# A change to a kernel

A Trainium2 kernel in raw Bass. Each change is traced through the code before it is run; then its result is given, and at the end why.

## The inputs

From the reference program:

~~~python
D_MODEL = 1024
BATCH = 1
SEQ = 256
DEPTH = 2
HGRN_HEADS = 4
HGRN_HEAD_DIM = 128
HGRN_WIDTH = HGRN_HEADS * HGRN_HEAD_DIM
HGRN_CHUNK = 64
SB_HEADS = 8
SB_HEAD_DIM = 64
SB_WIDTH = SB_HEADS * SB_HEAD_DIM
SB_BLOCK = 128
FFN_DIM = 3584
N_EXPERTS = 8
TOP_K = 2
RMS_EPS = 1e-6
IN_WIDTH = 4 * HGRN_WIDTH + 3 * SB_WIDTH + 2 * D_MODEL
GRID_W = 64
CTX_LEN = 256
HEAD_DIM = 64
MIX_WIDTH = D_MODEL
GROUP_WIDTH = MIX_WIDTH // 2
N_Q_HEADS = GROUP_WIDTH // HEAD_DIM
N_KV_HEADS = N_Q_HEADS // 4
KV_WIDTH = N_KV_HEADS * HEAD_DIM
HYENA_WIDTH = GROUP_WIDTH
HYENA_ORDER = 2
HYENA_SHORT_CONV = 3
HYENA_EMB = 33
HYENA_HIDDEN = 64
HYENA_DECAY_TARGET = 1e-2
HYENA_SHORT_DECAY_PCT = 0.3
HYENA_LONG_DECAY_PCT = 1.5
Q_BLOCK = 128
WINDOW = 128
NA_ROWS = 8
NA_COLS = 16
ROPE_THETA = 10000.0
EPS = 1e-6
NEG_INF = -1e30
N_EVEN = (DEPTH + 1) // 2
N_ODD = DEPTH // 2
EVEN_SPLITS = (GROUP_WIDTH, KV_WIDTH, KV_WIDTH, (HYENA_ORDER + 1) * HYENA_WIDTH, GROUP_WIDTH, HYENA_WIDTH)
def setup_inputs(seed=0):
    out = dict(first_inputs(seed))
    for name, value in second_inputs(seed + 1).items():
        if name != "x":
            out[name + "_2"] = value
    return out
def setup_inputs(seed=0):
    import zlib
    import numpy as np
    out = dict(_drawn_inputs(seed))
    spreads = {}
    factors = {'hgrn_lb_logits': 2.962,
     'hgrn_out_norm': 2.982,
     'glob_q_norm_2': 8.0,
     'glob_k_norm_2': 8.0,
     'hy_conv_b_2': 2.693,
     'win_q_norm_2': 8.0,
     'win_k_norm_2': 8.0,
     'win_sink_2': 8.0,
     'nat_q_norm_2': 8.0,
     'nat_k_norm_2': 8.0,
     'nat_rpb_2': 38.292}
    for name, (base, spread) in spreads.items():
        noise = np.random.default_rng([zlib.crc32(name.encode()), seed]).standard_normal(out[name].shape)
        drawn = base * np.exp(spread * noise) if base else spread * noise
        out[name] = jnp.asarray(drawn.astype(out[name].dtype))
    for name, factor in factors.items():
        out[name] = (out[name] * factor).astype(out[name].dtype)
    return out
~~~

## The kernel

This version passes the check below. Parts that the changes do not touch are left out, as marked.

~~~python
from contextlib import ExitStack
import numpy as np
# ... lines 3 to 8 stand in the diff
ALU = mybir.AluOpType
AX = mybir.AxisListType
P = 128
D = 1024
KD = D // P
S = 256
F = 3584
# ... lines 16 to 21 stand in the diff
IN1 = 22
IN2 = 13
ADA = 12
OUTP = 4
FSTEP = F // 256
FFN = 3 * FSTEP
LAYER1 = IN1 + OUTP + OUTP
BLOCK1 = LAYER1 + FFN + LAYER1 + E * FFN
# ... lines 30 to 33 left out
C_Q, C_K, C_V, C_HU, C_G, C_HG = 0, 4, 5, 6, 18, 22
# ... lines 35 to 43 left out
def constants():
# ... lines 45 to 48 left out
    c[:, K_1024:K_1024 + P] = 1.0 / D
# ... lines 50 to 90 left out
def two_blocks(nc, panels, x_in, ctx_in, consts_in, small_in, dft_in, decay_in, pos_in, w1_in, w2_in, w3_in,
               skip_in, rpb_in, out):
    stack = ExitStack()
    with stack:
        def sb(name, words, parts=P, dt=F32):
            return stack.enter_context(nc.sbuf_tensor(name, [parts, words], dt))
        sems = {}
        def sem(name):
            if name not in sems:
                sems[name] = stack.enter_context(nc.semaphore(name))
            return sems[name]
        seen = {}
        def nth(eng, name, k=1):
            key = (eng.engine, name)
            seen[key] = seen.get(key, 0) + k
            return seen[key]
# ... lines 107 to 115 stand in the diff
        rstd = sb("rstd", 512)
        ada = sb("ada", 48)
        ada_a = sb("ada_a", 16)
        cond = sb("cond", 16)
        lbs = sb("lbs", 32)
        stat = sb("stat", 16)
# ... lines 122 to 127 stand in the diff
        c3 = cT[:, :].rearrange("p (k n) -> p k n", k=KD)
        ones1 = cst[:, K_ONE:K_ONE + 1]
        eps1 = cst[:, K_EPS:K_EPS + 1]
        def K(at, n=P):
            return cst[:, at:at + n]
        def bank(b, n=1):
            return ps[:, b:b + n, :].rearrange("p b n -> p (b n)")
        def slot(p, a, b):
            s = p % RING
            return ring[:, s * PW + a:s * PW + b]
# ... lines 138 to 142 left out
        def attention_units(layer):
            us = []
            def gqa(c, half, qt, stream, kind):
                r = slice(half * 64, half * 64 + 64)
                first = 0 if stream == 0 else 2
                us.append(dict(
# ... lines 149 to 151 left out
                    v=lambda n: proj[:, C_V * 512 + (first + n) * P + half * 64:][:, 0:64],
# ... lines 153 to 155 left out
                    y=yT[r, c * 512 + stream * S + qt * P:][:, 0:P]))
            def neighbour(h, qt):
                half, c = h % 2, h // 2
                r = slice(half * 64, half * 64 + 64)
                us.append(dict(
# ... lines 161 to 165 left out
                    y=yT[r, (4 + c) * 512 + qt * P:][:, 0:P]))
# ... lines 167 to 183 left out
        def probs(i):
            return arena[:, 6144 + (i % 3) * 520:][:, 0:520]
        def probsT(i):
# ... lines 187 to 202 stand in the diff
                sp.dma_start(ring[:, s * PW:(s + 1) * PW], panels[bass.ds(p, 1), :, :].rearrange("a p n -> p (a n)")) \
                  .then_inc(LANDED[s], 16)
            sp.dma_start(xT[:, :], x_in).then_inc(sem("inputs_landed"), 16)
            sp.dma_start(sml[:, :], small_in).then_inc(sem("inputs_landed"), 16)
            sp.dma_start(cst[:, :], consts_in).then_inc(sem("inputs_landed"), 16)
            for s in range(RING):
                load(s, s)
            sp.dma_start(cT[:, :], ctx_in).then_inc(sem("context_landed"), 16)
            full = PANELS // RING
            with sp.Fori(1, full) as r:
                for s in range(RING):
                    sp.wait_ge(DONE, r * RING + (s - RING + 1))
                    load(r * RING + s, s)
            for p in range(full * RING, PANELS):
                sp.wait_ge(DONE, p - RING + 1)
                load(p, p % RING)
        @block.tensor
        def _(pe):
            at = [0]
            def mm(o, w, m, start, stop, skip=False):
                return nc.tensor.matmul(o, w, m, start=start, stop=stop, skip_group_check=skip)
            def landed(p, rounds=0):
                pe.wait_ge(LANDED[p % RING], 16 * (p // RING + 1) + rounds * 16)
            def take():
                p = at[0]
                at[0] += 1
                landed(p)
                return p
            def panel_T(p, b, n, rhs):
                for m in range(2):
                    o = bank(b)[:, m * 256:m * 256 + n] if n <= 256 else bank(b + m)
                    for k in range(KD):
                        last = mm(o, slot(p, k * 256 + m * P, k * 256 + (m + 1) * P), rhs(k), k == 0, k == KD - 1)
                return last
            def norm(streams=1):
                pe.wait_ge(sem("squares_ready"), nth(pe, "squares_ready"))
                for s in range(streams):
                    for k in range(KD):
                        last = mm(bank(0)[:, s * S:(s + 1) * S], K(K_1024), h3[:, k, s * S:(s + 1) * S],
                                  k == 0, k == KD - 1)
                last.then_inc(sem("mean_square_ready"), 1)
            def project1():
                pe.wait_ge(sem("h_ready"), nth(pe, "h_ready", KD))
                for p in range(IN1):
# ... lines 247 to 250 left out
                    if p < 18:
                        last = panel_T(q, p % 8, S, lambda k: h3[:, k, 0:S])
                    else:
                        for tb in range(2):
                            for k in range(KD):
                                last = mm(bank(p % 8)[:, tb * S:(tb + 1) * S], h3[:, k, tb * P:(tb + 1) * P],
                                          slot(q, k * 256, (k + 1) * 256), k == 0, k == KD - 1)
                    last.then_inc(DONE, 1)
# ... lines 259 to 299 left out
            def stick():
                pe.wait_ge(sem("hgrn_done"), nth(pe, "hgrn_done"))
                for g in range(2):
                    L = arena[:, g * 3072:g * 3072 + 1536]
                    W = arena[:, g * 3072 + 1536:(g + 1) * 3072]
# ... lines 305 to 323 left out
                    for i in range(4):
# ... lines 325 to 327 left out
                        w = W[:, i * 384:(i + 1) * 384]
# ... lines 329 to 331 left out
            def mix_out():
                pe.wait_ge(sem("o_a_ready"), nth(pe, "o_a_ready"))
                pe.wait_ge(sem("o_b_ready"), nth(pe, "o_b_ready", 2))
                for j in range(2):
                    for br in range(2):
                        q = take()
                        for m in range(4):
                            o = bank(4 * j + 2 * br + m // 2)[:, (m % 2) * S:(m % 2 + 1) * S]
                            for k in range(4):
                                last = mm(o, slot(q, k * 512 + m * P, k * 512 + (m + 1) * P),
                                          y3[:, 4 * br + k, 0:S], k == 0, k == 3)
                        last.then_inc(DONE, 1)
                pe.wait_ge(sem("mixed_ready"), nth(pe, "mixed_ready", 2))
                for j in range(OUTP):
                    panel_T(take(), j, S, lambda k: h3[:, k, 0:S]).then_inc(DONE, 1)
            def ffn(p0, e=0):
                hb = [arena[:, 1024:1536], arena[:, 1536:2048]]
                def up(p, f, r):
                    for j in range(2):
                        landed(p + j, r)
                        panel_T(p + j, 2 * j + f % 2, S, lambda k: h3[:, k, 0:S]).then_inc(DONE, 1)
                def down(p, f, r, count):
                    landed(p, r)
                    pe.wait_ge(sem("hidden_ready"), count)
                    for k in range(2):
                        for m in range(KD):
                            last = mm(bank(4 + m // 2)[:, (m % 2) * S:(m % 2 + 1) * S],
# ... lines 359 to 365 stand in the diff
                for b in range(4):
# ... lines 367 to 378 stand in the diff
                    for k in range(KD):
                        last = mm(bank(1)[:, tb * 8:tb * 8 + 8], h3[:, k, tb * P:(tb + 1) * P],
                                  sml[:, S_ROUT + k * 8:S_ROUT + k * 8 + 8], k == 0, k == KD - 1)
                last.then_inc(sem("logits_ready"), 1)
                for j in range(4):
# ... lines 384 to 386 left out
                    for c in range(4):
                        last = nc.tensor.transpose(bank(j)[:, c * P:(c + 1) * P],
                                                   h3[:, half * 4 + c, tb * P:(tb + 1) * P], K(K_ID))
# ... lines 390 to 405 left out
                last.then_inc(sem("slot_weights_ready"), 1)
# ... lines 407 to 409 left out
            def scatter(e, count):
                for j in range(4):
                    if j >= 2:
                        pe.wait_ge(sem("rows_added"), count + (j - 1))
                    for m in range(2):
                        c = 2 * j + m
                        last = mm(bank(6 + j % 2)[:, m * S:(m + 1) * S], yS[:, c * P:(c + 1) * P],
                                  G[:, bass.ds(e * S, S)], True, True)
# ... lines 418 to 444 stand in the diff
                        for tb in range(2):
                            last = mm(bank(2 + half)[:, c * P:(c + 1) * P],
                                      hN[:, tb * D + (half * 4 + c) * P:][:, 0:P],
                                      SEL[:, bass.ds(e * S + tb * P, P)], tb == 0, tb == 1)
# ... lines 449 to 476 stand in the diff
                project1()
                hgrn()
                stick()
                mix_out()
# ... lines 481 to 489 stand in the diff
                    many = pe.value_load(crowded[0:1, 0:1], min_val=0, max_val=1)
                    with pe.If(many == 1):
                        with pe.Fori(0, E) as e:
                            ffn(at[0], e)
                    with pe.Else():
                        with pe.Fori(0, E) as e:
                            compact_expert(at[0], e)
                        pe.wait_ge(sem("rows_copied"), E + 1)
                        scatter(E, 4 * E)
                    at[0] += E * FFN
            norm()
            def hyena_filters():
                h1 = proj[0:64, 2304:2560]
                h2 = proj[0:64, 2560:2816]
                pe.wait_ge(sem("filter_tables_landed"), nth(pe, "filter_tables_landed", 16 * 7))
# ... lines 505 to 531 left out
            def adaln():
                if at[0] == BLOCK1:
# ... lines 534 to 536 left out
                for p in range(ADA):
                    q = take()
                    for k in range(KD):
                        last = mm(bank(1 + p // 2)[0:2, (p % 2) * 256:(p % 2 + 1) * 256], cond[:, 2 * k:2 * k + 2],
                                  slot(q, k * 256, (k + 1) * 256), k == 0, k == KD - 1)
                    last.then_inc(DONE, 1)
# ... lines 543 to 547 left out
            def project2(layer):
                pe.wait_ge(sem("h_mod_ready"), nth(pe, "h_mod_ready", 2 * KD))
                for p in range(IN2):
# ... lines 551 to 556 left out
                    if layer == 1 and p in (7, 8):
                        for tb in range(4):
                            for k in range(KD):
                                last = mm(bank(b, 2)[:, tb * S:(tb + 1) * S], h3[:, k, tb * P:(tb + 1) * P],
                                          slot(q, k * 256, (k + 1) * 256), k == 0, k == KD - 1)
                    elif p == 2:
                        for k in range(KD):
                            mm(bank(b), slot(q, k * 256, k * 256 + P), h3[:, k, :], k == 0, k == KD - 1)
                        for tb in range(4):
                            for k in range(KD):
                                last = mm(bank(b + 1)[:, tb * P:(tb + 1) * P], h3[:, k, tb * P:(tb + 1) * P],
                                          slot(q, k * 256 + P, (k + 1) * 256), k == 0, k == KD - 1)
                    else:
                        for m in range(2):
                            for k in range(KD):
                                last = mm(bank(b + m)[:, 0:n], slot(q, k * 256 + m * P, k * 256 + (m + 1) * P),
                                          h3[:, k, 0:n], k == 0, k == KD - 1)
                    last.then_inc(DONE, 1)
# ... lines 575 to 673 left out
            def out2(layer):
                n = 512 if layer == 0 else S
                pe.wait_ge(sem("y2_ready"), nth(pe, "y2_ready"))
                for j in range(OUTP):
# ... lines 678 to 682 left out
                    last.then_inc(DONE, 1)
# ... lines 684 to 695 left out
        def _(act):
# ... lines 697 to 701 left out
            def f(o, i, fn, **kw):
                return nc.scalar.activation(o, i, fn, **kw)
            panel = [0]
            def multiplied(k):
                panel[0] += k
                act.wait_ge(DONE, panel[0])
            def norm(first=False, streams=1):
                if first:
# ... lines 710 to 712 left out
                if streams == 2:
                    act.wait_ge(sem("context_landed"), 16)
                    step(f(h3[:, :, 0:S], x3, ACT.Square))
                    f(h3[:, :, S:512], c3, ACT.Square).then_inc(sem("squares_ready"), 1)
                else:
                    f(h3[:, :, 0:S], x3, ACT.Square).then_inc(sem("squares_ready"), 1)
# ... lines 719 to 721 left out
            def project1():
                for p in range(0, IN1, 2):
                    multiplied(1)
                    o = proj[:, p * 512:(p + 1) * 512]
                    f(o, bank(p % 8), ACT.Copy, scale=0.125 if p * 2 in (SQ, SQ + 2) else 1.0) \
                        .then_inc(sem("proj_even_copied"), 1)
                    panel[0] += 1
            def hgrn(layer):
# ... lines 730 to 734 left out
                step(f(q, proj[:, HQ * S:(HQ + 4) * S], ACT.Silu))
                f(proj[:, HOG * S:(HOG + 4) * S], proj[:, HOG * S:(HOG + 4) * S], ACT.Silu) \
# ... lines 737 to 757 left out
                f(arena[:, 8192:8704], bank(4), ACT.Copy).then_inc(sem("cross_copied"), 1)
# ... lines 759 to 763 left out
            def stick():
                for g in range(2):
                    L = arena[:, g * 3072:g * 3072 + 1536]
                    W = arena[:, g * 3072 + 1536:(g + 1) * 3072]
# ... lines 768 to 772 left out
                    f(W, W, ACT.Exp).then_inc(sem("stick_exp_ready"), 1)
                    act.wait_ge(sem("stick_o_ready"), nth(act, "stick_o_ready"))
                    for c in range(2):
                        ins = f(y3[:, 4 + 2 * g + c, 0:S], bank(4 + g)[:, c * S:(c + 1) * S], ACT.Copy)
# ... lines 777 to 779 left out
            def ffn(p0, e=0):
                sg = [arena[:, 0:512], arena[:, 512:1024]]
                def silu(p, f_, more):
                    act.wait_ge(DONE, more + (p + 1))
                    f(sg[f_ % 2], bank(f_ % 2), ACT.Silu).then_inc(sem("gate_silu_ready"), 1)
                silu(p0, 0, e * FFN)
                with act.Fori(0, FSTEP // 2 - 1) as i:
# ... lines 787 to 812 stand in the diff
                norm(first=layer == 0)
                project1()
                hgrn(layer)
                stick()
# ... lines 817 to 823 stand in the diff
                    for tb in range(2):
                        ins = f(rt[:, 16 + 8 * tb:24 + 8 * tb], rt[:, 8 * tb:8 * tb + 8], ACT.Exp,
                                bias=rt[:, 34 + tb:35 + tb])
# ... lines 827 to 839 stand in the diff
                    f(G[:, S:], bank(4, 4), ACT.Copy).then_inc(sem("slot_weights_copied"), 1)
                    act.wait_ge(sem("crowded_ready"), nth(act, "crowded_ready"))
                    many = act.value_load(crowded[0:1, 0:1], min_val=0, max_val=1)
                    with act.If(many == 1):
                        with act.Fori(0, E) as e:
                            ffn(panel[0], e)
                    with act.Else():
                        with act.Fori(0, E) as e:
                            compact_expert(panel[0], e)
# ... lines 849 to 854 stand in the diff
                for _ in range(2):
                    act.wait_ge(sem("filter_phase_ready"), nth(act, "filter_phase_ready"))
                    src = proj[0:64, 2944:3200]
                    dst = proj[0:64, 2304:2560] if _ == 0 else proj[0:64, 2560:2816]
                    f(dst, src, ACT.Sin).then_inc(sem("filter_hidden_ready"), 1)
# ... lines 860 to 864 left out
            def project2(layer):
                for p in range(IN2):
# ... lines 867 to 874 left out
                    f(o, i, ACT.Copy).then_inc(sem("pair_copied"), 1)
            def qk_norm(layer):
# ... lines 877 to 893 left out
                f(gates, gates, ACT.Silu).then_inc(sem("y_gates_ready"), 1)
            def hyena():
                nat = proj[:, (C_HU + 4) * 512:(C_HU + 12) * 512]
                for j in range(8):
                    act.wait_ge(sem("natural_ready"), nth(act, "natural_ready"))
                    f(nat[:, j * 512:(j + 1) * 512], bank(j % 2), ACT.Copy).then_inc(sem("natural_copied"), 1)
            def attend(layer):
                us = attention_units(layer)
                n = len(us)
                def turned_copy(j):
# ... lines 904 to 907 left out
                    f(probsT(j)[:, 0:kk], bank(2 + j % 2)[:, 0:kk], ACT.Copy).then_inc(sem("probsT_ready"), 1)
                for i in range(n + 2):
                    if i < n:
# ... lines 911 to 914 left out
                        if u["kind"] != "plain":
# ... lines 916 to 918 left out
                            f(scores_sb(i)[:, S:512], bank(6 + i % 2)[:, 0:S], ACT.Copy, scale=0.125) \
# ... lines 920 to 939 left out
            for layer in range(2):
                panel[0] += ADA
                if layer == 1:
                    act.wait_ge(sem("y2_ready"), nth(act, "y2_ready"))
                    for h in range(8):
                        for r in range(4):
                            src = bass.AP(rpb_in.tensor, h * 465 + (7 - r) * 31 + 15 - 63, [[1, 64], [31, 4], [1, 64]])
                            dst = arena[(r % 2) * 64:(r % 2) * 64 + 64, (h * 2 + r // 2) * S:(h * 2 + r // 2 + 1) * S]
                            act.dma_start(dst.rearrange("p (a b) -> p a b", a=4), src) \
                               .then_inc(sem("position_bias_landed"), 16)
                act.wait_ge(DONE, panel[0])
                f(arena[0:2, 6144:9216], ps[0:2, 1:7, :].rearrange("p b n -> p (b n)"), ACT.Copy) \
# ... lines 952 to 963 left out
        def _(pool):
            pool.memset(zrow[:, :], 0.0).then_inc(sem("accumulators_free"), 1)
# ... lines 966 to 978 left out
            for o in range(2):
# ... lines 980 to 986 left out
                pool.tensor_tensor(hm, a[:, :, 0, :], a[:, :, 1, :], ALU.subtract).then_inc(sem("taps_combined"), 1)
        @block.vector
        def _(dve):
# ... lines 990 to 992 left out
                ins.then_inc(sem("vector_steps"), 1)
                dve.wait_ge(sem("vector_steps"), chain[0])
            V = nc.vector
            panel = [0]
            def multiplied(k):
                panel[0] += k
                dve.wait_ge(DONE, panel[0])
            def signal(ins, name):
                ins.then_inc(sem(name), 1)
                made[name] = made.get(name, 0) + 1
                dve.wait_ge(sem(name), made[name])
            made = {}
# ... lines 1005 to 1026 left out
            def hgrn(layer):
# ... lines 1028 to 1042 left out
                if layer == 0:
                    signal(V.tensor_tensor(e0, lf, z, ALU.subtract), "key_exponent_ready")
                else:
                    step(V.scalar_tensor_tensor(lbs[:, 8:12], lbs[:, 0:4], 0.0, lbs[:, 4:8], ALU.min, ALU.subtract))
                    step(V.tensor_tensor(lbs[:, 12:16], lbs[:, 8:12], lbs[:, 0:4], ALU.subtract))
                    rest = lbs[:, 12:16].unsqueeze(2).to_broadcast([P, 4, S])
                    step(V.tensor_tensor(e0, lf, z, ALU.subtract))
                    signal(V.tensor_tensor(heads(e0), heads(e0), rest, ALU.add), "key_exponent_ready")
                    less = lbs[:, 0:4].unsqueeze(2).to_broadcast([P, 4, S])
                    step(V.tensor_tensor(heads(lf), heads(lf), less, ALU.subtract))
# ... lines 1053 to 1073 left out
                for lv in range(8):
# ... lines 1075 to 1078 left out
                    signal(V.tensor_tensor(v(E[lv % 2]), v(b), v(b)[:, :, B - 1:B].to_broadcast([P, 512 // B, 2 * B]),
                                           ALU.subtract), "level_exponent_ready")
# ... lines 1081 to 1106 left out
            def stick():
                strict = K(K_STRICT).unsqueeze(1).to_broadcast([P, 4, P])
                for g in range(2):
                    L = arena[:, g * 3072:g * 3072 + 1536]
                    W = arena[:, g * 3072 + 1536:(g + 1) * 3072]
# ... lines 1112 to 1119 left out
                    signal(V.tensor_scalar(v(W), z, 0.0, None, ALU.min), "stick_exponent_ready")
                    dve.wait_ge(sem("stick_exp_ready"), nth(dve, "stick_exp_ready"))
                    step(V.tensor_tensor(v(W)[:, :, 0:P], v(W)[:, :, 0:P], strict, ALU.mult))
                    signal(V.tensor_tensor(v(W)[:, :, S:384], v(W)[:, :, S:384], strict, ALU.mult),
                           "stick_weights_ready")
            def mix_out():
                dve.wait_ge(sem("gates_ready"), nth(dve, "gates_ready"))
                for j in range(2):
# ... lines 1128 to 1133 left out
                    signal(V.tensor_tensor(h3[:, 4 * j:4 * j + 4, 0:S], v(ga), v(gb), ALU.add), "mixed_ready")
# ... lines 1135 to 1142 left out
            def ffn(p0, e=0):
                sg = [arena[:, 0:512], arena[:, 512:1024]]
                hb = [arena[:, 1024:1536], arena[:, 1536:2048]]
                def gated(p, f, more, count):
# ... lines 1147 to 1160 stand in the diff
                project1()
                hgrn(layer)
                stick()
# ... lines 1164 to 1172 stand in the diff
                        if j < 3:
                            step(ins)
                        else:
                            signal(ins, "x_done")
                    made["accumulators_free"] = 1
                    announce("accumulators_free")
# ... lines 1179 to 1184 left out
            for tb in range(2):
# ... lines 1186 to 1188 left out
                more = rt[:, 64:128].rearrange("p (a b) -> p a b", a=8)
                tie = rt[:, 128:192].rearrange("p (a b) -> p a b", a=8)
                low = K(K_LOW, 64).rearrange("p (a b) -> p a b", a=8)
                step(V.tensor_tensor(more, other, own, ALU.is_gt))
                step(V.tensor_tensor(tie, other, own, ALU.is_equal))
                step(V.tensor_tensor(tie, tie, low, ALU.mult))
                step(V.tensor_tensor(more, more, tie, ALU.add))
                step(V.tensor_reduce(rt[:, 40 + 8 * tb:48 + 8 * tb], more, AX.X, ALU.add))
# ... lines 1197 to 1225 left out
            for tb in range(2):
                step(V.tensor_tensor(sel4[:, :, tb, :], K(K_IOTA).unsqueeze(1).to_broadcast([P, 8, P]),
                                     place[:, 8 * tb:8 * tb + 8].unsqueeze(2).to_broadcast([P, 8, P]), ALU.is_equal))
# ... lines 1229 to 1253 stand in the diff
                    o = xT[:, j * 512:(j + 1) * 512]
                    V.tensor_tensor(o, o, bank(6 + j % 2), ALU.add).then_inc(sem("rows_added"), 1)
                dve.wait_ge(sem("rows_added"), count + 4)
            def dense_expert(e):
                ffn(panel[0], e)
# ... lines 1259 to 1264 left out
                announce("accumulators_free")
# ... lines 1266 to 1268 left out
            with dve.If(many == 1):
                with dve.Fori(0, E) as e:
                    dense_expert(e)
            with dve.Else():
                with dve.Fori(0, E) as e:
                    compact_expert(panel[0], e)
                add_rows(4 * E)
            panel[0] += E * FFN
# ... lines 1277 to 1279 left out
            def hyena_filters():
                dve.wait_ge(sem("filter_tables_landed"), nth(dve, "filter_tables_landed", 16 * 7))
                arg = proj[0:64, 2944:3200]
                turn = proj[0:64, 3200:3456]
                for n in range(2):
# ... lines 1285 to 1287 left out
                    step(V.tensor_scalar(turn, arg, 1.0 / (2 * PI), None, ALU.mult))
                    step(V.tensor_scalar(turn, turn, 12582912.0, None, ALU.add))
                    step(V.tensor_scalar(turn, turn, 12582912.0, None, ALU.subtract))
                    for part in (6.28125, 0.0019350051879882812, 3.019916050561733e-07):
                        step(V.scalar_tensor_tensor(arg, turn, -part, arg, ALU.mult, ALU.add))
# ... lines 1293 to 1312 left out
            def modulate(layer):
                dve.wait_ge(sem("context_landed"), 16)
                panel[0] += ADA
# ... lines 1316 to 1326 left out
                for k in range(KD):
                    for s, src in enumerate((x3, c3)):
                        o = h3[:, k, s * S:(s + 1) * S]
                        step(V.scalar_tensor_tensor(o, src[:, k, :], ada_a[:, 2 * k + s:2 * k + s + 1],
# ... lines 1331 to 1349 left out
            def hyena():
                dve.wait_ge(sem("y_gates_ready"), nth(dve, "y_gates_ready"))
                for j in range(12):
                    src = proj[:, (C_HU + j) * 512:(C_HU + j + 1) * 512].rearrange("p (s t) -> p s t", s=2)
                    dst = hT[:, j * 512:(j + 1) * 512] if j < 8 else proj[:, (C_HU + j - 8) * 512:(C_HU + j - 7) * 512]
# ... lines 1355 to 1464 left out
def kernel(**inputs):
# ... lines 1466 to 1469 left out
    at = 0
# ... lines 1471 to 1530 left out
    arrays = dict(
        panels=panels, x=tokens(a["x"]), ctx=tokens(a["ctx_2"]), consts=constants(), small=small, dft=dft_tables(),
        decay=decay_table(), position=position_table(), w1=a["hy_w1_2"][0], w2=a["hy_w2_2"][0], w3=a["hy_w3_2"][0],
        skip=a["hy_skip_2"].reshape(1024), rpb=a["nat_rpb_2"][0, :, :, ::-1].reshape(-1))
# ... lines 1535 to 1541 left out
~~~

## The check

Each version is built for the chip and then run in the instruction-level simulator with its race detector on. The run must end, and the outputs must be finite and agree with the reference within bounds. A version can fail by a data race, a semaphore race, a deadlock, NaN or inf, wrong values, a read of memory that it has not written, or a refusal by the build. The simulator fills memory that was never written with NaN and refuses most reads of bytes that still belong to an earlier tile. The race detector takes semaphore waits and drains, with what follows from them, as order. Queue order serves between TensorE's matmuls and transposes, except in the row-tile case below; on another engine it does not order a compute instruction's write after an earlier compute instruction's read, whatever the distance. It also counts as data races, when nothing orders them, two engines on one PSUM bank and 32-partition quadrant, reads included; two matmuls from different row tiles of one tiling mode into one bank and quadrant; and two Pool instructions in which different Q7 cores both read or both write the same 16 partitions, the cores being counted from each operand's start partition. A wait on an engine's compute instruction covers its earlier compute instructions. Most reads of SBUF or PSUM bytes last written under another tensor's name are refused, padding included.

## Change 1, to the kernel above

~~~diff
--- before.py
+++ after.py
@@ -3,6 +3,7 @@
 import concourse.bass as bass
 from concourse import mybir
 F32 = mybir.dt.float32
+F32R = mybir.dt.float32r
 BF16 = mybir.dt.bfloat16
 I32 = mybir.dt.int32
 ACT = mybir.ActivationFunctionType
@@ -16,6 +17,7 @@
 E = 8
 PW = 2048
 RING = 6
+SPLIT = 3
 EPS = 1e-6
 PI = float(np.pi)
 SLOTS = 128
@@ -107,9 +109,13 @@
         ring = sb("ring", RING * PW)
         xT = sb("xT", KD * S)
         cT = sb("cT", KD * S)
+        at_hT = nc.sbuf_base
         hT = sb("hT", KD * 512)
+        at_proj = nc.sbuf_base
         proj = sb("proj", 26 * 512)
+        at_yT = nc.sbuf_base
         yT = sb("yT", KD * 512)
+        at_arena = nc.sbuf_base
         arena = sb("arena", 9728)
         cst = sb("cst", K_N)
         sml = sb("sml", S_N)
@@ -122,6 +128,16 @@
         rt = sb("rt", 400)
         zrow = sb("zrow", 640, dt=BF16)
         ps = stack.enter_context(nc.psum_tensor("ps", [P, 8, 512], F32))
+        def over(name, at, first, words):
+            return nc.alloc_sbuf_tensor_at(name, [P, words], F32R, offset=at + 4 * first)
+        W_high = over("W_high", at_proj, 0, SPLIT * PW)
+        W_low = over("W_low", at_proj, SPLIT * PW, SPLIT * PW)
+        h_high = over("h_high", at_yT, 0, KD * S)
+        h_low = over("h_low", at_yT, KD * S, KD * S)
+        xe_high = over("xe_high", at_hT, 0, KD * P)
+        xe_low = over("xe_low", at_hT, KD * P, KD * P)
+        hid_high = over("hid_high", at_arena, 2048, 1024)
+        hid_low = over("hid_low", at_arena, 3072, 1024)
         h3 = hT[:, :].rearrange("p (k n) -> p k n", k=KD)
         y3 = yT[:, :].rearrange("p (k n) -> p k n", k=KD)
         x3 = xT[:, :].rearrange("p (k n) -> p k n", k=KD)
@@ -187,16 +203,18 @@
             return arena[:, 7704 + (i % 2) * 512:][:, 0:512]
         def scores_sb(i):
             return arena[:, 4096 + (i % 2) * 520:4096 + (i % 2) * 520 + 520]
-        hN = proj[:, 4096:6144]
-        xeT = proj[:, 6144:7168]
-        yS = proj[:, 7168:8192]
-        G = proj[:, 9216:11520]
+        hN = yT[:, 0:2048]
+        yS = yT[:, 2048:3072]
+        G = arena[:, 6144:8448]
         SEL = arena[:, 4096:6144]
         SELW = arena[:, 6144:8192]
         crowded = stack.enter_context(nc.sbuf_tensor("crowded", [1, 1], I32))
         block = stack.enter_context(nc.Block())
         LANDED = [sem(f"panel_landed_{s}") for s in range(RING)]
         DONE = sem("panels_multiplied")
+        def split(t, p, a, b):
+            s = p % SPLIT
+            return t[:, s * PW + a:s * PW + b]
         @block.sync
         def _(sp):
             def load(p, s):
@@ -359,7 +377,6 @@
                                       slot(p, k * D + m * P, k * D + (m + 1) * P),
                                       hb[f % 2][:, k * S:(k + 1) * S], False, True, True)
                     last.then_inc(DONE, 1)
-                h0 = hid[0]
                 er = e * (FFN // RING)
                 up(p0, 0, er)
                 pe.wait_ge(sem("accumulators_free"), e + accs[0])
@@ -367,12 +384,54 @@
                     mm(bank(4 + b), zrow[:, 0:P], zrow[:, P:640], True, False, True)
                 with pe.Fori(0, FSTEP // 2 - 1) as i:
                     up(p0 + 2, 1, er + i)
-                    down(p0 + 4, 0, er + i, e * FSTEP + i * 2 + (h0 + 1))
+                    down(p0 + 4, 0, er + i, e * FSTEP + i * 2 + 1)
                     up(p0 + 5, 0, er + i)
-                    down(p0 + 7, 1, er + i, e * FSTEP + i * 2 + (h0 + 2))
+                    down(p0 + 7, 1, er + i, e * FSTEP + i * 2 + 2)
                 up(p0 + 38, 1, er)
-                down(p0 + 40, 0, er, e * FSTEP + (h0 + FSTEP - 1))
-                down(p0 + 41, 1, er, e * FSTEP + (h0 + FSTEP))
+                down(p0 + 40, 0, er, e * FSTEP + (FSTEP - 1))
+                down(p0 + 41, 1, er, e * FSTEP + FSTEP)
+            def mm3(o, w, m, start, stop, skip=False):
+                mm(o, w[0], m[0], start, False, skip)
+                mm(o, w[0], m[1], False, False, skip)
+                return mm(o, w[1], m[0], False, stop, skip)
+            def W(p, a, b):
+                return split(W_high, p, a, b), split(W_low, p, a, b)
+            def dense_layer(p0):
+                def up(p, b, count):
+                    pe.wait_ge(sem("panel_split"), count)
+                    for m in range(2):
+                        for k in range(KD):
+                            last = mm3(bank(b)[:, m * S:(m + 1) * S], W(p, k * 256 + m * P, k * 256 + (m + 1) * P),
+                                       (h_high[:, k * S:(k + 1) * S], h_low[:, k * S:(k + 1) * S]),
+                                       k == 0, k == KD - 1)
+                    last.then_inc(DONE, 1)
+                def down(p, f, count, hidden):
+                    pe.wait_ge(sem("panel_split"), count)
+                    pe.wait_ge(sem("hidden_split"), hidden)
+                    for k in range(2):
+                        a = (f % 2) * 512 + k * S
+                        for m in range(KD):
+                            last = mm3(bank(4 + m // 2)[:, (m % 2) * S:(m % 2 + 1) * S],
+                                       W(p, k * D + m * P, k * D + (m + 1) * P),
+                                       (hid_high[:, a:a + S], hid_low[:, a:a + S]), False, True, True)
+                    last.then_inc(DONE, 1)
+                pe.wait_ge(sem("h_split"), nth(pe, "h_split", KD))
+                up(p0, 0, 1)
+                up(p0 + 1, 2, 2)
+                pe.wait_ge(sem("accumulators_free"), 1)
+                for b in range(4):
+                    mm(bank(4 + b), zrow[:, 0:P], zrow[:, P:640], True, False, True)
+                with pe.Fori(0, FSTEP // 2 - 1) as i:
+                    up(p0 + 2, 1, i * 6 + 3)
+                    up(p0 + 3, 3, i * 6 + 4)
+                    down(p0 + 4, 0, i * 6 + 5, i * 2 + 1)
+                    up(p0 + 5, 0, i * 6 + 6)
+                    up(p0 + 6, 2, i * 6 + 7)
+                    down(p0 + 7, 1, i * 6 + 8, i * 2 + 2)
+                up(p0 + 38, 1, 39)
+                up(p0 + 39, 3, 40)
+                down(p0 + 40, 0, 41, FSTEP - 1)
+                down(p0 + 41, 1, 42, FSTEP)
             def router():
                 pe.wait_ge(sem("h_ready"), nth(pe, "h_ready", KD))
                 for tb in range(2):
@@ -418,27 +477,28 @@
                     last.then_inc(sem("rows_spread"), 1)
             def compact_expert(p0, e):
                 hd = [arena[:, 1024:1280], arena[:, 1536:1792]]
-                hT2 = [arena[:, 1280:1536], arena[:, 1792:2048]]
-                er = e * (FFN // RING)
-                def up(p, b, r):
-                    landed(p, r)
+                e1 = e * FFN + FFN
+                f1 = e * FSTEP + FSTEP
+                def up(p, b, count):
+                    pe.wait_ge(sem("panel_split"), count)
                     for k in range(KD):
-                        last = mm(bank(b)[:, 0:S], xeT[:, k * P:(k + 1) * P], slot(p, k * 256, (k + 1) * 256),
-                                  k == 0, k == KD - 1)
+                        last = mm3(bank(b)[:, 0:S], (xe_high[:, k * P:(k + 1) * P], xe_low[:, k * P:(k + 1) * P]),
+                                   W(p, k * 256, (k + 1) * 256), k == 0, k == KD - 1)
                     last.then_inc(DONE, 1)
                 def turn(f, count):
-                    pe.wait_ge(sem("c_hidden_ready"), count)
+                    pe.wait_ge(sem("hidden_made"), count)
                     for k in range(2):
                         last = nc.tensor.transpose(bank(6)[:, k * P:(k + 1) * P], hd[f % 2][:, k * P:(k + 1) * P],
                                                    K(K_ID))
-                    last.then_inc(sem("c_hidden_turned"), 1)
-                def down(p, f, r, count):
-                    landed(p, r)
-                    pe.wait_ge(sem("c_hidden_copied"), count)
+                    last.then_inc(sem("hidden_turned"), 1)
+                def down(p, f, count, hidden):
+                    pe.wait_ge(sem("panel_split"), count)
+                    pe.wait_ge(sem("hidden_split"), hidden)
                     for k in range(2):
+                        a = (f % 2) * 512 + k * P
                         for n in range(2):
-                            last = mm(bank(4 + n), hT2[f % 2][:, k * P:(k + 1) * P],
-                                      slot(p, k * D + n * 512, k * D + (n + 1) * 512), False, True, True)
+                            last = mm3(bank(4 + n), (hid_high[:, a:a + P], hid_low[:, a:a + P]),
+                                       W(p, k * D + n * 512, k * D + (n + 1) * 512), False, True, True)
                     last.then_inc(DONE, 1)
                 for half in range(2):
                     for c in range(4):
@@ -449,28 +509,29 @@
                 last.then_inc(sem("tokens_gathered"), 1)
                 pe.wait_ge(sem("rows_copied"), e + 1)
                 scatter(e, e * 4)
-                pe.wait_ge(sem("tokens_copied"), e * 2 + 2)
-                up(p0, 0, er)
+                pe.wait_ge(sem("tokens_split"), e + 1)
+                up(p0, 0, e1 + 1)
                 for b in range(2):
                     mm(bank(4 + b), zrow[:, 0:P], zrow[:, P:640], True, False, True)
                 pe.wait_ge(sem("rows_added"), e * 4 + 4)
-                up(p0 + 1, 2, er)
+                up(p0 + 1, 2, e1 + 2)
                 with pe.Fori(0, FSTEP // 2 - 1) as i:
-                    up(p0 + 2, 1, er + i)
-                    turn(0, e * FSTEP + i * 2 + 1)
-                    up(p0 + 3, 3, er + i)
-                    down(p0 + 4, 0, er + i, e * FSTEP + i * 2 + 1)
-                    up(p0 + 5, 0, er + i)
-                    turn(1, e * FSTEP + i * 2 + 2)
-                    up(p0 + 6, 2, er + i)
-                    down(p0 + 7, 1, er + i, e * FSTEP + i * 2 + 2)
-                up(p0 + 38, 1, er)
-                turn(0, e * FSTEP + (FSTEP - 1))
-                up(p0 + 39, 3, er)
-                down(p0 + 40, 0, er, e * FSTEP + (FSTEP - 1))
-                turn(1, e * FSTEP + FSTEP)
-                down(p0 + 41, 1, er, e * FSTEP + FSTEP)
-            hid, accs = [0], [1]
+                    s, h = e1 + i * 6, f1 + i * 2
+                    up(p0 + 2, 1, s + 3)
+                    turn(0, h + 1)
+                    up(p0 + 3, 3, s + 4)
+                    down(p0 + 4, 0, s + 5, h + 1)
+                    up(p0 + 5, 0, s + 6)
+                    turn(1, h + 2)
+                    up(p0 + 6, 2, s + 7)
+                    down(p0 + 7, 1, s + 8, h + 2)
+                up(p0 + 38, 1, e1 + 39)
+                turn(0, f1 + (FSTEP - 1))
+                up(p0 + 39, 3, e1 + 40)
+                down(p0 + 40, 0, e1 + 41, f1 + (FSTEP - 1))
+                turn(1, f1 + FSTEP)
+                down(p0 + 41, 1, e1 + 42, f1 + FSTEP)
+            accs = [1]
             pe.wait_ge(sem("inputs_landed"), 48)
             for layer in range(2):
                 norm()
@@ -481,9 +542,8 @@
                 norm()
                 if layer == 0:
                     pe.wait_ge(sem("h_ready"), nth(pe, "h_ready", KD))
-                    ffn(at[0])
+                    dense_layer(at[0])
                     at[0] += FFN
-                    hid[0] += FSTEP
                     accs[0] += 2
                 else:
                     router()
@@ -787,26 +847,48 @@
                     silu(p0 + 2, 1, e * FFN + i * 6)
                     silu(p0 + 5, 0, e * FFN + i * 6)
                 silu(p0 + 38, 1, e * FFN)
-            def compact_expert(p0, e):
-                sg = [arena[:, 0:256], arena[:, 512:768]]
-                hT2 = [arena[:, 1280:1536], arena[:, 1792:2048]]
+            def high_part(p, before, rounds):
+                act.wait_ge(LANDED[p % RING], rounds * 16 + 16 * (p // RING + 1))
+                act.wait_ge(DONE, before + (p - 2))
+                f(split(W_high, p, 0, PW), ring[:, (p % RING) * PW:(p % RING + 1) * PW], ACT.Copy) \
+                    .then_inc(sem("panel_high"), 1)
+            def silu_and_high(p0, e, before, n, src, made):
+                sg = [arena[:, 0:n], arena[:, 512:512 + n]]
+                eF, eR = e * FFN, e * (FFN // RING)
                 def silu(p, f_, more):
                     act.wait_ge(DONE, more + (p + 1))
-                    f(sg[f_ % 2], bank(f_ % 2)[:, 0:S], ACT.Silu).then_inc(sem("c_gate_silu_ready"), 1)
-                def copy(f_, count):
-                    act.wait_ge(sem("c_hidden_turned"), count)
-                    f(hT2[f_ % 2], bank(6)[:, 0:S], ACT.Copy).then_inc(sem("c_hidden_copied"), 1)
+                    f(sg[f_ % 2], bank(f_ % 2)[:, 0:n], ACT.Silu).then_inc(sem("gate_activated"), 1)
+                def hidden(f_, count):
+                    act.wait_ge(sem(made), count)
+                    a = (f_ % 2) * 512
+                    f(hid_high[:, a:a + n], src(f_), ACT.Copy).then_inc(sem("hidden_high"), 1)
+                silu(p0, 0, eF)
+                for p in range(2, 5):
+                    high_part(p0 + p, eF, eR)
+                with act.Fori(0, FSTEP // 2 - 1) as i:
+                    for j in range(1, 3):
+                        silu(p0 + 3 * j - 1, j, eF + i * 6)
+                        hidden(j - 1, before + i * 2 + j)
+                        for p in range(3 * j + 2, 3 * j + 5):
+                            high_part(p0 + p, eF + i * 6, eR + i)
+                silu(p0 + 38, 1, eF)
+                hidden(0, before + (FSTEP - 1))
+                high_part(p0 + 41, eF, eR)
+                hidden(1, before + FSTEP)
+            def dense_layer(p0):
+                high_part(p0, 0, 0)
+                for k in range(KD):
+                    act.wait_ge(sem("h_ready"), nth(act, "h_ready"))
+                    f(h_high[:, k * S:(k + 1) * S], h3[:, k, 0:S], ACT.Copy).then_inc(sem("h_high_ready"), 1)
+                high_part(p0 + 1, 0, 0)
+                hb = [arena[:, 1024:1536], arena[:, 1536:2048]]
+                silu_and_high(p0, 0, 0, 512, lambda f_: hb[f_ % 2], "hidden_made")
+            def compact_expert(p0, e):
+                high_part(p0, e * FFN, e * (FFN // RING))
                 act.wait_ge(sem("tokens_gathered"), e + 1)
-                f(xeT[:, 0:512], bank(2), ACT.Copy).then_inc(sem("tokens_copied"), 1)
-                silu(p0, 0, e * FFN)
-                with act.Fori(0, FSTEP // 2 - 1) as i:
-                    silu(p0 + 2, 1, e * FFN + i * 6)
-                    copy(0, e * FSTEP + i * 2 + 1)
-                    silu(p0 + 5, 0, e * FFN + i * 6)
-                    copy(1, e * FSTEP + i * 2 + 2)
-                silu(p0 + 38, 1, e * FFN)
-                copy(0, e * FSTEP + (FSTEP - 1))
-                copy(1, e * FSTEP + FSTEP)
+                f(xe_high[:, :], bank(2, 2), ACT.Copy).then_inc(sem("tokens_high"), 1)
+                high_part(p0 + 1, e * FFN, e * (FFN // RING))
+                silu_and_high(p0, e, e * FSTEP + FSTEP, 256, lambda f_: bank(6)[:, 0:S], "hidden_turned")
                 act.wait_ge(DONE, e * FFN + (p0 + FFN))
                 f(yS, bank(4, 2), ACT.Copy).then_inc(sem("rows_copied"), 1)
             for layer in range(2):
@@ -817,7 +899,7 @@
                 panel[0] += 2 * OUTP
                 norm()
                 if layer == 0:
-                    ffn(panel[0])
+                    dense_layer(panel[0])
                     panel[0] += FFN
                 else:
                     act.wait_ge(sem("router_max_ready"), nth(act, "router_max_ready"))
@@ -827,13 +909,6 @@
                         if tb == 0:
                             step(ins)
                     ins.then_inc(sem("router_exp_ready"), 1)
-                    act.dma_start(proj[0:64, 0:2048], w3_in).then_inc(sem("filter_tables_landed"), 16)
-                    act.dma_start(proj[0:33, 2048:2304], pos_in).then_inc(sem("filter_tables_landed"), 16)
-                    act.dma_start(proj[0:33, 2816:2880], w1_in).then_inc(sem("filter_tables_landed"), 16)
-                    act.dma_start(proj[0:64, 2880:2944], w2_in).then_inc(sem("filter_tables_landed"), 16)
-                    act.dma_start(proj[:, 8192:9216], decay_in).then_inc(sem("filter_tables_landed"), 16)
-                    act.dma_start(proj[:, 11776:12800], skip_in.partition_broadcast(P)) \
-                       .then_inc(sem("filter_tables_landed"), 16)
                     act.wait_ge(sem("h_turned"), nth(act, "h_turned"))
                     f(hN, bank(0, 4), ACT.Copy).then_inc(sem("h_tokens_copied"), 1)
                     act.wait_ge(sem("slot_weights_ready"), nth(act, "slot_weights_ready"))
@@ -849,6 +924,13 @@
                     panel[0] += E * FFN
             norm()
             act.wait_ge(sem("combine_free"), nth(act, "combine_free"))
+            act.dma_start(proj[0:64, 0:2048], w3_in).then_inc(sem("filter_tables_landed"), 16)
+            act.dma_start(proj[0:33, 2048:2304], pos_in).then_inc(sem("filter_tables_landed"), 16)
+            act.dma_start(proj[0:33, 2816:2880], w1_in).then_inc(sem("filter_tables_landed"), 16)
+            act.dma_start(proj[0:64, 2880:2944], w2_in).then_inc(sem("filter_tables_landed"), 16)
+            act.dma_start(proj[:, 8192:9216], decay_in).then_inc(sem("filter_tables_landed"), 16)
+            act.dma_start(proj[:, 11776:12800], skip_in.partition_broadcast(P)) \
+               .then_inc(sem("filter_tables_landed"), 16)
             act.dma_start(arena[:, 4096:6144], dft_in).then_inc(sem("filter_tables_landed"), 16)
             f(cond[:, :], sml[:, S_COND:S_COND + 16], ACT.Silu).then_inc(sem("cond_ready"), 1)
             def hyena_filters():
@@ -1147,14 +1229,55 @@
                     dve.wait_ge(DONE, more + (p + 2))
                     dve.wait_ge(sem("gate_silu_ready"), count)
                     V.tensor_tensor(hb[f % 2], sg[f % 2], bank(2 + f % 2), ALU.mult).then_inc(sem("hidden_ready"), 1)
-                h0 = hid[0]
-                gated(p0, 0, e * FFN, e * FSTEP + (h0 + 1))
+                gated(p0, 0, e * FFN, e * FSTEP + 1)
                 with dve.Fori(0, FSTEP // 2 - 1) as i:
-                    gated(p0 + 2, 1, e * FFN + i * 6, e * FSTEP + i * 2 + (h0 + 2))
-                    gated(p0 + 5, 0, e * FFN + i * 6, e * FSTEP + i * 2 + (h0 + 3))
-                gated(p0 + 38, 1, e * FFN, e * FSTEP + (h0 + FSTEP))
+                    gated(p0 + 2, 1, e * FFN + i * 6, e * FSTEP + i * 2 + 2)
+                    gated(p0 + 5, 0, e * FFN + i * 6, e * FSTEP + i * 2 + 3)
+                gated(p0 + 38, 1, e * FFN, e * FSTEP + FSTEP)
                 dve.wait_ge(DONE, e * FFN + (p0 + FFN))
-            hid = [0]
+            def low_part(p, count):
+                dve.wait_ge(sem("panel_high"), count)
+                s = p % SPLIT
+                V.tensor_tensor(split(W_low, p, 0, PW), ring[:, (p % RING) * PW:(p % RING + 1) * PW],
+                                proj[:, s * PW:(s + 1) * PW], ALU.subtract).then_inc(sem("panel_split"), 1)
+            def hidden_and_low(p0, more, first, before, n, src):
+                sg = [arena[:, 0:n], arena[:, 512:512 + n]]
+                hb = [arena[:, 1024:1024 + n], arena[:, 1536:1536 + n]]
+                def hidden(p, f, more, count):
+                    dve.wait_ge(DONE, more + (p + 2))
+                    dve.wait_ge(sem("gate_activated"), count)
+                    V.tensor_tensor(hb[f % 2], sg[f % 2], bank(2 + f % 2)[:, 0:n], ALU.mult) \
+                        .then_inc(sem("hidden_made"), 1)
+                def hidden_low(f, count):
+                    dve.wait_ge(sem("hidden_high"), count)
+                    a = (f % 2) * 512
+                    V.tensor_tensor(hid_low[:, a:a + n], src(f), arena[:, 2048 + a:2048 + a + n], ALU.subtract) \
+                        .then_inc(sem("hidden_split"), 1)
+                low_part(p0 + 2, first + 3)
+                hidden(p0, 0, more, before + 1)
+                low_part(p0 + 3, first + 4)
+                low_part(p0 + 4, first + 5)
+                with dve.Fori(0, FSTEP // 2 - 1) as i:
+                    for j in range(1, 3):
+                        hidden_low(j - 1, before + i * 2 + j)
+                        low_part(p0 + 3 * j + 2, first + i * 6 + (3 * j + 3))
+                        hidden(p0 + 3 * j - 1, j, more + i * 6, before + i * 2 + (j + 1))
+                        low_part(p0 + 3 * j + 3, first + i * 6 + (3 * j + 4))
+                        low_part(p0 + 3 * j + 4, first + i * 6 + (3 * j + 5))
+                hidden_low(0, before + (FSTEP - 1))
+                low_part(p0 + 41, first + 42)
+                hidden(p0 + 38, 1, more, before + FSTEP)
+                hidden_low(1, before + FSTEP)
+            def dense_layer(p0):
+                low_part(p0, 1)
+                for k in range(KD):
+                    dve.wait_ge(sem("h_high_ready"), nth(dve, "h_high_ready"))
+                    V.tensor_tensor(h_low[:, k * S:(k + 1) * S], h3[:, k, 0:S], yT[:, k * S:(k + 1) * S],
+                                    ALU.subtract).then_inc(sem("h_split"), 1)
+                low_part(p0 + 1, 2)
+                hb = [arena[:, 1024:1536], arena[:, 1536:2048]]
+                hidden_and_low(p0, 0, 0, 0, 512, lambda f: hb[f % 2])
+                dve.wait_ge(DONE, p0 + FFN)
             dve.wait_ge(sem("inputs_landed"), 48)
             for layer in range(2):
                 norm(S_MIX + layer * KD)
@@ -1164,9 +1287,8 @@
                 mix_out()
                 norm(S_FFN + layer * KD)
                 if layer == 0:
-                    ffn(panel[0])
+                    dense_layer(panel[0])
                     panel[0] += FFN
-                    hid[0] += FSTEP
                     for j in range(4):
                         o = xT[:, j * 512:(j + 1) * 512]
                         ins = V.tensor_tensor(o, o, bank(4 + j), ALU.add)
@@ -1229,25 +1351,19 @@
                 step(V.tensor_tensor(selw4[:, :, tb, :], sel4[:, :, tb, :],
                                      rt[:, 200 + 8 * tb:208 + 8 * tb].unsqueeze(2).to_broadcast([P, 8, P]), ALU.mult))
             announce("weighted_selection_ready")
+            dve.wait_ge(sem("slot_weights_ready"), nth(dve, "slot_weights_ready"))
             step(V.memset(G[:, 0:S], 0.0))
             signal(V.memset(yS, 0.0), "rows_copied")
             announce("accumulators_free")
             def compact_expert(p0, e):
-                sg = [arena[:, 0:256], arena[:, 512:768]]
-                hd = [arena[:, 1024:1280], arena[:, 1536:1792]]
-                def gated(p, f, more, count):
-                    dve.wait_ge(DONE, more + (p + 2))
-                    dve.wait_ge(sem("c_gate_silu_ready"), count)
-                    V.tensor_tensor(hd[f % 2], sg[f % 2], bank(2 + f % 2)[:, 0:S], ALU.mult) \
-                        .then_inc(sem("c_hidden_ready"), 1)
-                dve.wait_ge(sem("tokens_gathered"), e + 1)
-                V.tensor_copy(xeT[:, 512:1024], bank(3)).then_inc(sem("tokens_copied"), 1)
+                first = e * FFN + FFN
+                low_part(p0, first + 1)
+                dve.wait_ge(sem("tokens_high"), e + 1)
+                V.tensor_tensor(xe_low[:, :], bank(2, 2), hT[:, 0:KD * P], ALU.subtract) \
+                    .then_inc(sem("tokens_split"), 1)
                 add_rows(e * 4)
-                gated(p0, 0, e * FFN, e * FSTEP + 1)
-                with dve.Fori(0, FSTEP // 2 - 1) as i:
-                    gated(p0 + 2, 1, e * FFN + i * 6, e * FSTEP + i * 2 + 2)
-                    gated(p0 + 5, 0, e * FFN + i * 6, e * FSTEP + i * 2 + 3)
-                gated(p0 + 38, 1, e * FFN, e * FSTEP + FSTEP)
+                low_part(p0 + 1, first + 2)
+                hidden_and_low(p0, e * FFN, first, e * FSTEP + FSTEP, 256, lambda f: bank(6)[:, 0:S])
             def add_rows(count):
                 for j in range(4):
                     dve.wait_ge(sem("rows_spread"), count + (j + 1))
~~~

### Trace

1. Hunks in order.
 - F32R and SPLIT = 3 are added, with byte marks taken before hT, proj, yT and arena.
 - Eight F32R tensors are laid by `alloc_sbuf_tensor_at` over those four: W_high on proj words 0..6143, W_low on 6144..12287, h_high and h_low on yT 0..2047 and 2048..4095, xe_high and xe_low on hT 0..1023 and 1024..2047, hid_high and hid_low on arena 2048..3071 and 3072..4095.
 - hN and yS move to yT; G moves to arena 6144..8447.
 - PE: `ffn` drops h0. `mm3`, `W` and `dense_layer` are new; `compact_expert` waits on panel_split, hidden_made and hidden_split and increments hidden_turned.
 - ACT: `high_part`, `silu_and_high`, a new `dense_layer` and `compact_expert`. Six filter-table DMAs move after the combine_free wait.
 - DVE: `low_part`, `hidden_and_low` and `dense_layer`; a slot_weights_ready wait before the G memset; `compact_expert` rewritten.

2. Space. The overlays sit inside existing tensors. proj has 26*512 = 13312 words and 12288 are used. yT has 4096 words and 4096 are used. hT has 4096 and 2048 are used. arena has 9728, and hid_low ends at 4096. No new bytes are needed.

3. Is each `mm3` operand legal? Both operands are F32R and the output is a slice of the F32 `ps`. The widest moving operand is 512 (`n * 512` in compact down), one bank. The stationary operands are 128 columns. The writers of W_high, W_low, h_high, h_low and the hid and xe tensors write through the F32R name, so the split value is produced as F32R. The accumulating triples pass start only on the first matmul. In down, start is False after the zrow matmuls with start True on banks 4..7. The m=0 and m=1 groups in up share a bank but run one after the other, so the second start clears bits of a finished group only. This closes.

4. Panel flow in layer 0, with p0 = IN1 + 2*OUTP = 30. ACT `high_part(30)` waits panel_landed_0 >= 16*6 and DONE >= 28. The last panel that reads a given split slot is p-3, whose completion is DONE >= p-2, so slot reuse is guarded. DVE `low_part` waits panel_high, and therefore follows the same DONE wait. The ring slot reloads on DONE, which PE posts after waiting panel_split, so both splitters have finished reading. For proj itself, the gates are read by DVE before mixed_ready, and PE waits for that before panels 26..29, so DONE >= 28 covers them.

5. Does the dense layer advance on its counts?
 - First trip: PE up(30) needs split 1 and h_split 8; up(31) needs split 2. ACT silu needs DONE 31. DVE hidden needs DONE 32 and gate 1. High parts 32, 33 and 34 need DONE 30, 31 and 32.
 - Loop i=0: silu needs DONE 33, which up(32) with split 3 gives. ACT hidden needs hidden_made 1, and DVE hidden_low needs hidden_high 1. PE down(34) needs split 5 and hidden_split 1. High part 37 needs DONE 35, which down(34) gives.
 - Middle trip i=3: PE up(32) waits split 21, and DVE produces count 3*6+3 in the preceding trip.
 - Last: down(71) needs split 42 and hidden_split 14; DVE ends with `hidden_low(1, FSTEP)`, count 14.
 No cycle exists in the counts here.

6. Who wrote the bytes each new read names? ACT writes `f(split(W_high, p, 0, PW), ring[...], ACT.Copy)`. DVE then reads `proj[:, s * PW:(s + 1) * PW]`. For p = 30, s = 0: proj words 0..2047, the very bytes just written as W_high. Was there a write under the name proj in between? The `panel_high` wait with count 1 orders this read directly after ACT's W_high write, and no printed line writes proj between them. The check refuses most reads of bytes last written under another tensor's name. W_high is a separate tensor from `alloc_sbuf_tensor_at`, not a slice or view of proj. Thus the first `low_part(p0, 1)` in layer 0 makes a refused read, on every schedule.

7. The same pattern recurs. `h_low` reads `yT[:, k * S:...]` after h_high was written; `hidden_low` reads `arena[:, 2048 + a:...]` after hid_high; compact reads `hT[:, 0:KD * P]` after xe_high. The PE reads use the writers' names, so those are fine.

8. Reads under moved names. hN is written by ACT through yT and read through yT; yS and G likewise use their parent names. G shares arena with SELW (6144..8191), and the new `dve.wait_ge(sem("slot_weights_ready"), ...)` keeps the memset behind PE's reads. ACT writes `G[:, S:]` behind the same semaphore. This closes.

9. Filter tables. Six DMAs plus the dft DMA make 7, matching `16 * 7`. They now follow combine_free, hence the last expert, while W_high and W_low still occupy proj before that. The line that increments combine_free is left out.

10. Layer 1 compact counts, p0 = 102, e = 0. panel_split: dense left 42 and PE waits 43, which DVE gives. hidden_made: dense left 14 and `turn(0, h + 1)` waits 15, which DVE gives. hidden_split: waits 15 after 14. Now ACT: `silu_and_high(p0, e, e * FSTEP + FSTEP, 256, ..., "hidden_turned")` calls `act.wait_ge(sem(made), count)` with count 14 + 0 + 1 = 15. Did the dense layer raise hidden_turned? Its PE code has no `turn`, and its ACT code waits on hidden_made. The only printed increment is in compact `turn`, which gives 1. PE then does up(p0 + 3) and stops in down(p0 + 4) at hidden_split 15, which needs DVE's hidden_low, which needs hidden_high 15, which needs ACT past hidden_turned 15. These waits form a deadlock, in layer 1.

11. The crowded branch. `ffn` counts there use gate_silu_ready and hidden_ready, which layer 0 no longer increments, so dropping h0 is consistent.

12. Weighing. Two faults are certain on the printed lines. The refused read comes first, at panel 30 in layer 0. The hidden_turned wait of 15 against one increment would hang the compact expert loop, but only well after that read. The forecast is a refused read of bytes that belong to another tensor, with the deadlock behind it if reads through the overlaid names were let through.

Verdict before the run: it reads memory that it has not written, or goes out of bounds (chance of passing: 2 in 100).

### Result

The version failed with a data race.

~~~text
RaceCondition: Single-core race (core 0)
WRITE(hT) without proper synchronization with prior op READ(hT) which is Activation instruction #55, but this WRITE is only synchronized with Activation instructions through #53.
Prior Instruction I-5096 : ACT Activation wait:S[h_ready]>=1 out=[dt.float32r@h_high_51_set:[[2048, 128], [1, 256]]] in=[dt.float32@hT_set:[[4096, 128], [1, 256]], 0, 1, 0] func=ActivationFunctionType.Copy  update:S[h_high_ready]++1
Current Instruction I-6394 : DVE TensorScalarPtr wait:S[vector_steps]>=25 out=[dt.float32@hT_set:[[4096, 128], [1, 256]]] in=[dt.float32@xT_set:[[2048, 128], [1, 256]], dt.float32@sml_set+16:[[259, 128], [1, 1]], dt.float32@rstd_set:[[512, 128], [1, 256]]] op0=AluOpType.mult reverse0=False op1=AluOpType.mult reverse1=False apply_transpose=False is_tensor_scalar_addr=False is_scalar_tensor_tensor=True is_tensor_tensor_scan=False negate_second_output=False  update:S[h_ready]++1
~~~

## Trying a fix

The message sets an ACT copy of `h3` into `h_high`, waiting for h_ready >= 1, against the later DVE norm write of hT. DVE raises h_ready KD times in each norm of layer 0, so the mixer norm of layer 0 already gives 1 to 8. PE consumed those in `project1`; ACT's new `dense_layer` starts its own `nth` at 1. All eight copies can therefore run before the second norm writes. A repair must skip the first KD counts on ACT, giving waits 9 to 16. Behind it stand the faults of steps 6, 7 and 10: overlay bytes read through proj, yT, arena and hT, and the hidden_turned wait of 15 where only compact `turn` counts. The reads take the writers' names; that count drops its FSTEP.

~~~diff
--- before.py
+++ after.py
@@ -878,4 +878,5 @@
             def dense_layer(p0):
                 high_part(p0, 0, 0)
+                nth(act, "h_ready", KD)
                 for k in range(KD):
                     act.wait_ge(sem("h_ready"), nth(act, "h_ready"))
@@ -889,5 +890,5 @@
                 f(xe_high[:, :], bank(2, 2), ACT.Copy).then_inc(sem("tokens_high"), 1)
                 high_part(p0 + 1, e * FFN, e * (FFN // RING))
-                silu_and_high(p0, e, e * FSTEP + FSTEP, 256, lambda f_: bank(6)[:, 0:S], "hidden_turned")
+                silu_and_high(p0, e, e * FSTEP, 256, lambda f_: bank(6)[:, 0:S], "hidden_turned")
                 act.wait_ge(DONE, e * FFN + (p0 + FFN))
                 f(yS, bank(4, 2), ACT.Copy).then_inc(sem("rows_copied"), 1)
@@ -1240,5 +1241,5 @@
                 s = p % SPLIT
                 V.tensor_tensor(split(W_low, p, 0, PW), ring[:, (p % RING) * PW:(p % RING + 1) * PW],
-                                proj[:, s * PW:(s + 1) * PW], ALU.subtract).then_inc(sem("panel_split"), 1)
+                                split(W_high, p, 0, PW), ALU.subtract).then_inc(sem("panel_split"), 1)
             def hidden_and_low(p0, more, first, before, n, src):
                 sg = [arena[:, 0:n], arena[:, 512:512 + n]]
@@ -1252,5 +1253,5 @@
                     dve.wait_ge(sem("hidden_high"), count)
                     a = (f % 2) * 512
-                    V.tensor_tensor(hid_low[:, a:a + n], src(f), arena[:, 2048 + a:2048 + a + n], ALU.subtract) \
+                    V.tensor_tensor(hid_low[:, a:a + n], src(f), hid_high[:, a:a + n], ALU.subtract) \
                         .then_inc(sem("hidden_split"), 1)
                 low_part(p0 + 2, first + 3)
@@ -1273,5 +1274,5 @@
                 for k in range(KD):
                     dve.wait_ge(sem("h_high_ready"), nth(dve, "h_high_ready"))
-                    V.tensor_tensor(h_low[:, k * S:(k + 1) * S], h3[:, k, 0:S], yT[:, k * S:(k + 1) * S],
+                    V.tensor_tensor(h_low[:, k * S:(k + 1) * S], h3[:, k, 0:S], h_high[:, k * S:(k + 1) * S],
                                     ALU.subtract).then_inc(sem("h_split"), 1)
                 low_part(p0 + 1, 2)
@@ -1360,5 +1361,5 @@
                 low_part(p0, first + 1)
                 dve.wait_ge(sem("tokens_high"), e + 1)
-                V.tensor_tensor(xe_low[:, :], bank(2, 2), hT[:, 0:KD * P], ALU.subtract) \
+                V.tensor_tensor(xe_low[:, :], bank(2, 2), xe_high[:, :], ALU.subtract) \
                     .then_inc(sem("tokens_split"), 1)
                 add_rows(e * 4)
~~~

ACT now waits for h_ready 9 to 16, each raised by the norm that writes the slice it copies. The hidden_turned waits run from 1 to FSTEP for expert 0, matching the turns on PE, while hidden_high and hidden_split keep the 14 left by layer 0. No space is added. The new risk is the Vector engine reading F32R operands beside F32 ones; left-out lines may also order the moved filter tables less well than needed. A pass is more likely than not. Chance of passing: 66 in 100.

The patched version passed the check.

The run confirms the patched whole; it was not run on a chip. The line `nth(act, "h_ready", KD)` cures the race by moving ACT's waits to 9 to 16, and gives up only ACT copies that started before their slices were written. The change of `before` to `e * FSTEP` and the four reads through the writers' names were not tested alone, so neither the deadlock nor a refused read was shown by a run.

## Why change 1 failed

The check takes semaphore waits as order, and a wait orders only behind the increments that it has to count, with what follows from them. The semaphore never restarts, so a new waiter has to begin past the earlier norm's increments. Before the change, PE was the printed reader of these `h3` slices in layer 0, and its `nth(pe, "h_ready", KD)`, called once in `project1` and again in the layer 0 branch, kept its count in step.

The Trainium skill, in "Trainium Architecture — The Big Picture", likewise calls unsynced concurrent access to the same memory a real hazard. On a chip h_high could hold the squares that ACT's own `norm()` wrote into `h3` just before `dense_layer`, in place of the normalised values. DVE's later subtraction would put the difference into h_low, making it large, and `mm3` omits the low-by-low product. Accuracy is then harmed by an unmeasured amount (not run).

The trace in hindsight. Step 5 is incomplete. The counts that it gives hold, but it counted `h_split 8` and the panel semaphores and never ACT's `act.wait_ge(sem("h_ready"), nth(act, "h_ready"))`, so it asked only whether the waits end and not whether this one waits for the right norm.

Step 6's refused read fits the check's stated rule, but no run showed it. DVE's racing write stands in the norm, before `low_part(p0, 1)` on the same engine, so the race is met first. Step 12's ranking and its forecast of a refused read are wrong for that reason, and so is step 6's claim that the read is made on every schedule: the failing run ended before it. The patched version reads through `split(W_high, p, 0, PW)` and its fellows, so it has no such read at those places.

Step 10's deadlock holds by count: 15 awaited on `hidden_turned` where one increment is possible. It was masked in the failing run, and the patched version starts from `e * FSTEP`.

To carry over. When an engine begins to wait on a cumulative semaphore that others already use, count all increments made before the intended producer and compare with the existing waiters' values, since a per-engine counter that starts at 1 may be met long before.
